# Order of the head-group D score matmuls, and the final layer-norm row split between ScalarE and VectorE

A Trainium2 kernel in raw Bass, reviewed for correctness before it was run.

## The reference

~~~python
import jax, jax.numpy as jnp
from jax import lax
import numpy as np
D_MODEL = 1024
BATCH = 1
SEQ = 256
DEPTH = 2
DEC_BATCH = 1
DEC_SEQ = 32
PAST_LEN = 128
CHUNK = 64
Q_BLOCK = 128
HEAD_DIM = 64
ROPE_THETA = 10000.0
N_HEADS_A = 4
N_KV_A = 2
WINDOW_A = 128
N_HEADS_B = 4
N_IDX_HEADS = 4
IDX_DIM = 64
TOPK_MAX = 256
N_HEADS_C = 4
N_HEADS_D = 4
Q_LORA = 256
KV_LORA = 128
NOPE_DIM = 64
ROPE_DIM = 32
V_DIM_D = 64
D_MIX = (N_HEADS_A + N_HEADS_B + N_HEADS_C) * HEAD_DIM + N_HEADS_D * V_DIM_D
D_FF = 2816
DN_ALPHA = (2 * DEPTH) ** 0.25
DN_BETA = (8 * DEPTH) ** -0.25
LN_EPS = 1e-5
RMS_EPS = 1e-6
IN_SPLITS = (
    N_HEADS_A * HEAD_DIM, N_KV_A * HEAD_DIM, N_KV_A * HEAD_DIM,
    N_HEADS_B * HEAD_DIM, HEAD_DIM, HEAD_DIM,
    N_IDX_HEADS * IDX_DIM, IDX_DIM, N_IDX_HEADS,
    N_HEADS_C * HEAD_DIM, N_HEADS_C * HEAD_DIM, N_HEADS_C * HEAD_DIM,
    Q_LORA, KV_LORA, ROPE_DIM,
)
D_IN = sum(IN_SPLITS)
kernel_name = 'hybrid_streaming_encoder_step'
def layer_norm(x, g, b):
    xf = x.astype(jnp.float32)
    mu = jnp.mean(xf, -1, keepdims=True)
    var = jnp.mean(jnp.square(xf - mu), -1, keepdims=True)
    return ((xf - mu) * lax.rsqrt(var + LN_EPS) * g + b).astype(x.dtype)
def rms_norm(x, g):
    xf = x.astype(jnp.float32)
    return (xf * lax.rsqrt(jnp.mean(xf * xf, -1, keepdims=True) + RMS_EPS) * g).astype(x.dtype)
def rope(x, pos):
    half = x.shape[-1] // 2
    inv = jnp.power(ROPE_THETA, -jnp.arange(half, dtype=jnp.float32) / half)
    ang = pos.astype(jnp.float32)[:, None] * inv[None, :]
    cos = jnp.cos(ang)[:, None, :]
    sin = jnp.sin(ang)[:, None, :]
    x1 = x[..., :half].astype(jnp.float32)
    x2 = x[..., half:].astype(jnp.float32)
    return jnp.concatenate([x1 * cos - x2 * sin, x2 * cos + x1 * sin], -1).astype(x.dtype)
def swiglu(x, w_gate, w_up, w_down):
    return (jax.nn.silu(x @ w_gate) * (x @ w_up)) @ w_down
def chunk_visible(q_pos, k_pos):
    return (k_pos // CHUNK)[None, :] <= (q_pos // CHUNK)[:, None]
def sweep_query_blocks(fn, q_args, q_pos):
    S = q_pos.shape[0]
    if S <= Q_BLOCK:
        return fn(*q_args, q_pos)
    nb = S // Q_BLOCK
    def blocks(a):
        return jnp.swapaxes(a.reshape((a.shape[0], nb, Q_BLOCK) + a.shape[2:]), 0, 1)
    xs = (tuple(blocks(a) for a in q_args), q_pos.reshape(nb, Q_BLOCK))
    out = lax.map(lambda z: fn(*z[0], z[1]), xs)
    out = jnp.swapaxes(out, 0, 1)
    return out.reshape((out.shape[0], S) + out.shape[3:])
def project(h, pos, w_in, g_cq, g_ckv, w_uq):
    B, S, _ = h.shape
    offs = np.cumsum(IN_SPLITS)[:-1].tolist()
    (qa, ka, va, qb, kb, vb, qi, ki, wi, qc, kc, vc, cq, ckv, kr) = jnp.split(h @ w_in, offs, axis=-1)
    qd = (rms_norm(cq, g_cq) @ w_uq).reshape(B, S, N_HEADS_D, NOPE_DIM + ROPE_DIM)
    qd = jnp.concatenate([qd[..., :NOPE_DIM], rope(qd[..., NOPE_DIM:], pos)], -1)
    return dict(
        qa=rope(qa.reshape(B, S, N_HEADS_A, HEAD_DIM), pos),
        ka=rope(ka.reshape(B, S, N_KV_A, HEAD_DIM), pos),
        va=va.reshape(B, S, N_KV_A, HEAD_DIM),
        qb=rope(qb.reshape(B, S, N_HEADS_B, HEAD_DIM), pos),
        kb=rope(kb.reshape(B, S, 1, HEAD_DIM), pos).reshape(B, S, HEAD_DIM),
        vb=vb,
        qi=rope(qi.reshape(B, S, N_IDX_HEADS, IDX_DIM), pos),
        ki=rope(ki.reshape(B, S, 1, IDX_DIM), pos).reshape(B, S, IDX_DIM),
        wi=wi * (N_IDX_HEADS * IDX_DIM) ** -0.5,
        qc=qc.reshape(B, S, N_HEADS_C, HEAD_DIM),
        kc=kc.reshape(B, S, N_HEADS_C, HEAD_DIM),
        vc=vc.reshape(B, S, N_HEADS_C, HEAD_DIM),
        qd=qd,
        ckv=rms_norm(ckv, g_ckv),
        kr=rope(kr.reshape(B, S, 1, ROPE_DIM), pos).reshape(B, S, ROPE_DIM),
    )
def sink_attend(q, k, v, sinks, mask):
    kv, g = q.shape[-3], q.shape[-2]
    s = jnp.einsum('...tkgd,...skd->...kgts', q, k).astype(jnp.float32) * HEAD_DIM ** -0.5
    if mask is not None:
        s = jnp.where(mask, s, -jnp.inf)
    sink = sinks.astype(jnp.float32).reshape(kv, g, 1, 1)
    m = jnp.maximum(jnp.max(s, -1, keepdims=True), sink)
    p = jnp.exp(s - m)
    p = p / (jnp.sum(p, -1, keepdims=True) + jnp.exp(sink - m))
    return jnp.einsum('...kgts,...skd->...tkgd', p.astype(v.dtype), v)
def swa_banded(q, k, v, sinks):
    B, S, H, D = q.shape
    nb, W, G = S // CHUNK, WINDOW_A // CHUNK, N_HEADS_A // N_KV_A
    qb = q.reshape(B, nb, CHUNK, N_KV_A, G, D)
    def band(x):
        xb = x.reshape(B, nb, CHUNK, N_KV_A, D)
        xp = jnp.pad(xb, ((0, 0), (W, 0), (0, 0), (0, 0), (0, 0)))
        return jnp.concatenate([xp[:, j:j + nb] for j in range(W + 1)], axis=2)
    src = jnp.arange(nb)[:, None] - W + jnp.arange(W + 1)[None, :]
    valid = jnp.repeat(src >= 0, CHUNK, axis=1)
    o = sink_attend(qb, band(k), band(v), sinks, valid[:, None, None, None, :])
    return o.reshape(B, S, H * D)
def dsa_block(q, qi, w, q_pos, k, v, ki, k_pos, topk):
    logits = jnp.einsum('bthd,bsd->bths', qi, ki)
    score = jnp.einsum('bths,bth->bts', jax.nn.relu(logits), w).astype(jnp.float32)
    score = jnp.where(chunk_visible(q_pos, k_pos), score, -jnp.inf)
    top_val, sel = lax.top_k(score, topk)
    valid = jnp.isfinite(top_val)
    gather = jax.vmap(lambda a, i: a[i])
    kg = gather(k, sel)
    vg = gather(v, sel)
    s = jnp.einsum('bthd,btkd->bhtk', q, kg).astype(jnp.float32) * HEAD_DIM ** -0.5
    s = jnp.where(valid[:, None], s, -jnp.inf)
    p = jax.nn.softmax(s, axis=-1)
    return jnp.einsum('bhtk,btkd->bthd', p.astype(vg.dtype), vg)
def sb_block(q, q_pos, k, v, k_pos):
    z = jnp.einsum('bthd,bshd->bhts', q, k).astype(jnp.float32) * HEAD_DIM ** -0.5
    causal = k_pos[None, :] < q_pos[:, None]
    log_beta = jax.nn.log_sigmoid(z)
    log_keep = jnp.where(causal, jax.nn.log_sigmoid(-z), 0.0)
    between = lax.cumsum(log_keep, axis=3, reverse=True) - log_keep
    a = jnp.where(causal, jnp.exp(log_beta + between), 0.0)
    return jnp.einsum('bhts,bshd->bthd', a.astype(v.dtype), v)
def mla_keys(ckv, kr, w_ukv):
    B, L, _ = ckv.shape
    kv = (ckv @ w_ukv).reshape(B, L, N_HEADS_D, NOPE_DIM + V_DIM_D)
    k = jnp.concatenate([kv[..., :NOPE_DIM],
                         jnp.broadcast_to(kr[:, :, None, :], (B, L, N_HEADS_D, ROPE_DIM))], -1)
    return k, kv[..., NOPE_DIM:]
def chunk_causal_attend(q, q_pos, k, v, k_pos):
    s = jnp.einsum('bthd,bshd->bhts', q, k).astype(jnp.float32) * (NOPE_DIM + ROPE_DIM) ** -0.5
    s = jnp.where(chunk_visible(q_pos, k_pos), s, -jnp.inf)
    p = jax.nn.softmax(s, axis=-1)
    return jnp.einsum('bhts,bshd->bthd', p.astype(v.dtype), v)
def mix_prompt(h, w_in, sinks, g_cq, g_ckv, w_uq, w_ukv, w_o):
    B, S, _ = h.shape
    pos = jnp.arange(S, dtype=jnp.int32)
    p = project(h, pos, w_in, g_cq, g_ckv, w_uq)
    o_a = swa_banded(p['qa'], p['ka'], p['va'], sinks)
    topk = min(TOPK_MAX, S // 4)
    o_b = sweep_query_blocks(
        lambda q, qi, w, qp: dsa_block(q, qi, w, qp, p['kb'], p['vb'], p['ki'], pos, topk),
        (p['qb'], p['qi'], p['wi']), pos)
    o_c = sweep_query_blocks(lambda q, qp: sb_block(q, qp, p['kc'], p['vc'], pos), (p['qc'],), pos)
    k_d, v_d = mla_keys(p['ckv'], p['kr'], w_ukv)
    o_d = sweep_query_blocks(lambda q, qp: chunk_causal_attend(q, qp, k_d, v_d, pos), (p['qd'],), pos)
    o = jnp.concatenate([o_a, o_b.reshape(B, S, -1), o_c.reshape(B, S, -1), o_d.reshape(B, S, -1)], -1) @ w_o
    state = (p['ka'][:, -WINDOW_A:], p['va'][:, -WINDOW_A:], p['kb'], p['vb'], p['ki'],
             p['kc'], p['vc'], p['ckv'], p['kr'])
    return o, state
def mix_step(h, caches, w_in, sinks, g_cq, g_ckv, w_uq, w_ukv, w_o):
    (c_ak, c_av, c_bk, c_bv, c_bi, c_ck, c_cv, c_dl, c_dr) = caches
    B, T, _ = h.shape
    P = c_bk.shape[1]
    pos = P + jnp.arange(T, dtype=jnp.int32)
    k_pos = jnp.arange(P + T, dtype=jnp.int32)
    p = project(h, pos, w_in, g_cq, g_ckv, w_uq)
    ka = jnp.concatenate([c_ak, p['ka']], 1)
    va = jnp.concatenate([c_av, p['va']], 1)
    qa = p['qa'].reshape(B, T, N_KV_A, N_HEADS_A // N_KV_A, HEAD_DIM)
    o_a = sink_attend(qa, ka, va, sinks, None).reshape(B, T, -1)
    kb = jnp.concatenate([c_bk, p['kb']], 1)
    vb = jnp.concatenate([c_bv, p['vb']], 1)
    ki = jnp.concatenate([c_bi, p['ki']], 1)
    topk = min(TOPK_MAX, (P + T) // 4)
    o_b = dsa_block(p['qb'], p['qi'], p['wi'], pos, kb, vb, ki, k_pos, topk)
    kc = jnp.concatenate([c_ck, p['kc']], 1)
    vc = jnp.concatenate([c_cv, p['vc']], 1)
    o_c = sb_block(p['qc'], pos, kc, vc, k_pos)
    k_d, v_d = mla_keys(jnp.concatenate([c_dl, p['ckv']], 1), jnp.concatenate([c_dr, p['kr']], 1), w_ukv)
    o_d = chunk_causal_attend(p['qd'], pos, k_d, v_d, k_pos)
    o = jnp.concatenate([o_a, o_b.reshape(B, T, -1), o_c.reshape(B, T, -1), o_d.reshape(B, T, -1)], -1) @ w_o
    state = (ka[:, -WINDOW_A:], va[:, -WINDOW_A:], p['kb'], p['vb'], p['ki'],
             p['kc'], p['vc'], p['ckv'], p['kr'])
    return o, state
def encoder_layer(h, mixer, ln_g, ln_b, f_gate, f_up, f_down):
    h = layer_norm(DN_ALPHA * h + 0.5 * swiglu(h, f_gate[0], f_up[0], f_down[0]), ln_g[0], ln_b[0])
    o, state = mixer(h)
    h = layer_norm(DN_ALPHA * h + o, ln_g[1], ln_b[1])
    h = layer_norm(DN_ALPHA * h + 0.5 * swiglu(h, f_gate[1], f_up[1], f_down[1]), ln_g[2], ln_b[2])
    return h, state
def setup_inputs(seed: int = 0) -> dict:
    key = jax.random.key(seed)
    ks = jax.random.split(key, 24)
    def nrm(k, shape, scale):
        return jax.random.normal(k, shape, jnp.float32) * scale
    win = min(WINDOW_A, PAST_LEN)
    return {
        'x_prompt': nrm(ks[0], (BATCH, SEQ, D_MODEL), 1.0),
        'x_sample': nrm(ks[1], (DEC_BATCH, DEC_SEQ, D_MODEL), 1.0),
        'cache_a_k': nrm(ks[2], (DEPTH, DEC_BATCH, win, N_KV_A, HEAD_DIM), 1.0),
        'cache_a_v': nrm(ks[3], (DEPTH, DEC_BATCH, win, N_KV_A, HEAD_DIM), 1.0),
        'cache_b_k': nrm(ks[4], (DEPTH, DEC_BATCH, PAST_LEN, HEAD_DIM), 1.0),
        'cache_b_v': nrm(ks[5], (DEPTH, DEC_BATCH, PAST_LEN, HEAD_DIM), 1.0),
        'cache_b_kidx': nrm(ks[6], (DEPTH, DEC_BATCH, PAST_LEN, IDX_DIM), 1.0),
        'cache_c_k': nrm(ks[7], (DEPTH, DEC_BATCH, PAST_LEN, N_HEADS_C, HEAD_DIM), 1.0),
        'cache_c_v': nrm(ks[8], (DEPTH, DEC_BATCH, PAST_LEN, N_HEADS_C, HEAD_DIM), 1.0),
        'cache_d_ckv': nrm(ks[9], (DEPTH, DEC_BATCH, PAST_LEN, KV_LORA), 1.0),
        'cache_d_krope': nrm(ks[10], (DEPTH, DEC_BATCH, PAST_LEN, ROPE_DIM), 1.0),
        'ln_g': 1.0 + nrm(ks[11], (DEPTH, 3, D_MODEL), 0.02),
        'ln_b': nrm(ks[12], (DEPTH, 3, D_MODEL), 0.02),
        'ffn_gate': nrm(ks[13], (DEPTH, 2, D_MODEL, D_FF), D_MODEL ** -0.5),
        'ffn_up': nrm(ks[14], (DEPTH, 2, D_MODEL, D_FF), D_MODEL ** -0.5),
        'ffn_down': nrm(ks[15], (DEPTH, 2, D_FF, D_MODEL), DN_BETA * D_FF ** -0.5),
        'w_in': nrm(ks[16], (DEPTH, D_MODEL, D_IN), D_MODEL ** -0.5),
        'attn_sinks': nrm(ks[17], (DEPTH, N_HEADS_A), 0.5),
        'g_cq': 1.0 + nrm(ks[18], (DEPTH, Q_LORA), 0.02),
        'g_ckv': 1.0 + nrm(ks[19], (DEPTH, KV_LORA), 0.02),
        'w_uq': nrm(ks[20], (DEPTH, Q_LORA, N_HEADS_D * (NOPE_DIM + ROPE_DIM)), Q_LORA ** -0.5),
        'w_ukv': nrm(ks[21], (DEPTH, KV_LORA, N_HEADS_D * (NOPE_DIM + V_DIM_D)), KV_LORA ** -0.5),
        'w_o': nrm(ks[22], (DEPTH, D_MIX, D_MODEL), DN_BETA * D_MIX ** -0.5),
    }
def reference(x_prompt, x_sample, cache_a_k, cache_a_v, cache_b_k, cache_b_v, cache_b_kidx,
              cache_c_k, cache_c_v, cache_d_ckv, cache_d_krope,
              ln_g, ln_b, ffn_gate, ffn_up, ffn_down, w_in, attn_sinks, g_cq, g_ckv, w_uq, w_ukv, w_o):
    hp, hs = x_prompt, x_sample
    states_p, states_s = [], []
    for l in range(DEPTH):
        mix_w = (w_in[l], attn_sinks[l], g_cq[l], g_ckv[l], w_uq[l], w_ukv[l], w_o[l])
        caches = (cache_a_k[l], cache_a_v[l], cache_b_k[l], cache_b_v[l], cache_b_kidx[l],
                  cache_c_k[l], cache_c_v[l], cache_d_ckv[l], cache_d_krope[l])
        norm_ffn = (ln_g[l], ln_b[l], ffn_gate[l], ffn_up[l], ffn_down[l])
        hp, st_p = encoder_layer(hp, lambda h: mix_prompt(h, *mix_w), *norm_ffn)
        hs, st_s = encoder_layer(hs, lambda h: mix_step(h, caches, *mix_w), *norm_ffn)
        states_p.append(st_p)
        states_s.append(st_s)
    (a_k_p, a_v_p, b_k_p, b_v_p, b_i_p, c_k_p, c_v_p, d_l_p, d_r_p) = [jnp.stack(z) for z in zip(*states_p)]
    (a_k_s, a_v_s, b_k_s, b_v_s, b_i_s, c_k_s, c_v_s, d_l_s, d_r_s) = [jnp.stack(z) for z in zip(*states_s)]
    return (hp, hs,
            a_k_p, a_v_p, b_k_p, b_v_p, b_i_p, c_k_p, c_v_p, d_l_p, d_r_p,
            a_k_s, a_v_s, b_k_s, b_v_s, b_i_s, c_k_s, c_v_s, d_l_s, d_r_s)
_drawn_inputs = setup_inputs
def setup_inputs(seed=0):
    import zlib
    import numpy as np
    out = dict(_drawn_inputs(seed))
    spreads = {}
    factors = {'cache_c_k': 4.801,
     'cache_d_krope': 3.36,
     'attn_sinks': 54.134,
     'g_cq': 8.0,
     'g_ckv': 2.867}
    for name, (base, spread) in spreads.items():
        noise = np.random.default_rng([zlib.crc32(name.encode()), seed]).standard_normal(out[name].shape)
        drawn = base * np.exp(spread * noise) if base else spread * noise
        out[name] = __import__('jax').numpy.asarray(drawn.astype(out[name].dtype))
    for name, factor in factors.items():
        out[name] = (out[name] * factor).astype(out[name].dtype)
    return out
~~~

## The kernel before

This version passed the check below.

Parts that the change does not touch are left out, as marked.

~~~python
from contextlib import ExitStack
import concourse.bass as bass
from concourse import mybir
ALU = mybir.AluOpType
ACT = mybir.ActivationFunctionType
F32 = mybir.dt.float32
F32R = mybir.dt.float32r
BF16 = mybir.dt.bfloat16
AX_X = mybir.AxisListType.X
P = 128
DEPTH = 2
D_MODEL, D_FF = 1024, 2816
SEQ, DEC, PAST = 256, 32, 128
TOK = SEQ + DEC
KEYS = TOK + PAST
SKEYS = PAST + DEC
KD = D_MODEL // P
KF = D_FF // P
HD = 64
Q_LORA, KV_LORA, ROPE_D = 256, 128, 32
V_A, V_B, V_C, W_I, V_R = 0, 128, 192, 448, 452
V_TOK = 484
STRIP = V_TOK // 4
TOPK_PROMPT, TOPK_SAMPLE = min(256, SEQ // 4), min(256, SKEYS // 4)
DN_ALPHA = (2 * DEPTH) ** 0.25
LN_EPS, RMS_EPS = 1e-5, 1e-6
HIDE = -1e30
TAKEN = -3e38
CH = 2048
GU_CHUNKS = KF
DOWN_SPLIT = (8, 8, 6)
DOWN_CHUNKS = 4 * len(DOWN_SPLIT)
FFN_CHUNKS = GU_CHUNKS + DOWN_CHUNKS
TM_CHUNKS, FM_CHUNKS = 2, 9
MIX_CHUNKS = TM_CHUNKS + FM_CHUNKS + 1
WO_CHUNKS = 4
FFN0_AT, MIX_AT = 0, FFN_CHUNKS
WO_AT = MIX_AT + MIX_CHUNKS
FFN1_AT = WO_AT + WO_CHUNKS
LAYER_CHUNKS = FFN1_AT + FFN_CHUNKS
TM_AT = MIX_AT + 2
POOL_LOW = tuple(range(WO_AT, FFN1_AT))
NRAW, NSPLIT = 3, 3
TURN, ALONE = 6, 4
TURNS = (GU_CHUNKS - ALONE) // TURN
assert TURNS * TURN + ALONE == GU_CHUNKS and TURN % NRAW == 0 and TURN % NSPLIT == 0
EARLY = (0, 1, 2, 3, 4)
EARLY_FFN, EARLY_MIX = 2, 2
BY_DVE = 3
ZW = SEQ + DEC + 2
# ... lines 51 to 66 left out
QI, QB, QA, QC = 0, 2, 4, 6
KI, KB, KA, CKV, KC, KR = 0, 1, 2, 3, 4, 6
FM_TILES = ((0, 1), (2, 3), (4, 5), (6, 7), (8, 9), (10, 11), (12,), (13,), (14,))
TILES, PAIRS = 15, 6
T_QI, T_KK, T_KA, T_KC, T_QC, T_QA, T_CQ, T_CKV, T_QB = 0, 2, 3, 4, 6, 8, 10, 12, 13
ROPES = ((T_QI, QI), (T_KK, None), (T_QA, QA), (T_QB, QB))
ROPED = 5
RUN = ("C", "A", "B", "D")
SOFT = ("A", "B", "D")
SCORES_AT = (2, 0, 4)
T_BANK = ((4, 5, 2, 3), (0, 1, 4, 5), (0, 1, 4, 5))
WO_ROW = {"A": 0, "B": 1, "C": 2, "D": 3}
D_SWAP = 3
TM_BANK = (2, 3, 6)
PV_BANK = (0, 4, 2, 0)
WO_PARTS = (("C", "A"), ("B", "D"))
SLOT = {"A": lambda h: h, "C": lambda h: h, "B": lambda h: 2 * (h % 2) + h // 2, "D": lambda h: 2 * (h % 2) + h // 2}
def tile_bank(t):
    return (0, 1, 4, 5, 7, 2)[t] if t < 6 else 7 - t % 2
def encoder_program(nc, weights, x_in, ln_gb, rms_g, sinks, k_cache, v_cache, tables, mats, masks, kr_tables,
                    out_y, out_k, out_ka, out_v, out_vs, out_va):
    ctx = ExitStack()
    with ctx:
# ... lines 90 to 167 left out
        ps = ctx.enter_context(nc.psum_tensor("ps", [P, 8, 512], F32))
# ... lines 169 to 174 left out
        m_blk0, m_a1, m_c1 = msk[:, 0:128], msk[:, 128:384], msk[:, 384:640]
        m_strict, id_bf = msk[:, 640:896], msk[:, 896:1024]
        rep_bf, _ = sb("rep_bf", [32, P], BF16, offset=max(ends))
        later_r, _ = sb("later_r", [P, P], F32R, offset=max(ends) + 256)
        def sem(name):
            return ctx.enter_context(nc.semaphore(name))
# ... lines 181 to 189 left out
        second_high, second_low = sem("second_high"), sem("second_low")
        high_ready = sem("high_ready")
        low_ready = sem("low_ready")
        chunk_used = sem("chunk_used")
        x_high_ready, x_low_ready = sem("x_high_ready"), sem("x_low_ready")
        h_ready = sem("h_ready")
        silu_ready, gated_ready = sem("silu_ready"), sem("gated_ready")
        hid_high_ready, hid_low_ready = sem("hid_high_ready"), sem("hid_low_ready")
        tile6_ready = sem("tile6_ready")
        z_ready = sem("z_ready")
        zsq_ready = sem("zsq_ready")
        zsq_added = sem("zsq_added")
        zsum_ready, zsqsum_ready = sem("zsum_ready"), sem("zsqsum_ready")
        all_squares_ready = sem("all_squares_ready")
        mean_ready, stat_ready = sem("mean_ready"), sem("stat_ready")
        zx_high_ready, zx_low_ready = sem("zx_high_ready"), sem("zx_low_ready")
        mean_copied = sem("mean_copied")
        columns_ready, half_low_ready = sem("columns_ready"), sem("half_low_ready")
        tokens_low_ready = sem("tokens_low_ready")
        tile_high_ready, tile_low_ready = sem("tile_high_ready"), sem("tile_low_ready")
        early_read, early_scaled = sem("early_read"), sem("early_scaled")
        msq_ready, var_ready = sem("msq_ready"), sem("var_ready")
        rstd_ready = sem("rstd_ready")
        centered, norm_ready = sem("centered"), sem("norm_ready")
        last_centered = sem("last_centered")
        values_copied = sem("values_copied")
        samples_read, rotary_copied = sem("samples_read"), sem("rotary_copied")
        half_ready, proj_copied = sem("half_ready"), sem("proj_copied")
        swapped, swap_read = sem("swapped"), sem("swap_read")
        rows_turned = [sem(f"rows_turned{r}") for r in range(4)]
        roped = sem("roped")
        squares_merged = sem("squares_merged")
        latent_squared, latent_summed = sem("latent_squared"), sem("latent_summed")
        latent_rstd_ready, latent_ready = sem("latent_rstd_ready"), sem("latent_ready")
        latent_high_ready, latent_low_ready = sem("latent_high_ready"), sem("latent_low_ready")
        d_projected = sem("d_projected")
        d_copied = sem("d_copied")
        logits_ready, relu_ready, scored = sem("logits_ready"), sem("relu_ready"), sem("scored")
        topk_done = sem("topk_done")
        scores_ready, max_ready, sink_ready = sem("scores_ready"), sem("max_ready"), sem("sink_ready")
        exp1_ready, exp_ready, probs_ready = sem("exp1_ready"), sem("exp_ready"), sem("probs_ready")
        transposed = sem("transposed")
        t_copied_act, t_copied_dve = sem("t_copied_act"), sem("t_copied_dve")
        c_scores_ready, c_log_ready = sem("c_scores_ready"), sem("c_log_ready")
        softplus_ready = sem("softplus_ready")
        c_high_ready, c_low_ready = sem("c_high_ready"), sem("c_low_ready")
        kr_roped, kr_projected, kr_copied, k_shared = sem("kr_roped"), sem("kr_projected"), sem("kr_copied"), sem("k_shared")
        c_sum_ready, c_weights_ready = sem("c_sum_ready"), sem("c_weights_ready")
        weighted_ready = sem("weighted_ready")
# ... lines 239 to 249 left out
        def down_bank(q):
            return (6, 4)[q % 2]
        def turned(r):
            return cq_x[:, :, :] if r == 1 else relu_l[:, 0:2 * TOK].rearrange("p (j t) -> p j t", j=2)
        def rotated_at(r):
# ... lines 255 to 287 left out
        def turn_blocks(eng, r):
            for b in range(4):
                other = b + 1 - 2 * (b % 2)
                eng.dma_start(turned(r)[32 * b:32 * b + 32], rope_x[32 * other:32 * other + 32, r % 2, :, :])\
                    .then_inc(rows_turned[r], 16)
        block = ctx.enter_context(nc.Block())
        @block.sync
        def _(sp):
            def load(l, local, m):
# ... lines 297 to 300 left out
                if c >= NRAW:
                    sp.wait_ge(low_ready, TURN * m + (c - NRAW + 1))
                if local in (TM_AT + NRAW, TM_AT + NRAW + 1):
                    sp.wait_ge(samples_read, 2 * l + local - TM_AT - NRAW + 1)
                sp.dma_start(raw[:, local % NRAW, 0:n], src).then_inc(raw_landed[c % NRAW], 16)
            def turn_rows(l, r):
                sp.wait_ge(proj_copied, TILES * l + rotated_at(r))
                if r == 2:
                    sp.wait_ge(scored, 3 * l + 1)
                if r == 3:
                    sp.wait_ge(roped, ROPED * l + 3)
                turn_blocks(sp, r)
            for pair in range(4):
                sp.dma_start(first_part(raw[:, 0, :], pair), first_part(weights[0, 0], pair)).then_inc(first_landed[pair], 16)
                sp.dma_start(hT[:, 2 * pair:2 * pair + 2, :], x_in[:, 2 * pair:2 * pair + 2, :]).then_inc(x_landed[pair], 16)
            for pair in range(4):
                sp.dma_start(first_part(raw[:, 1, :], pair), first_part(weights[0, 1], pair))\
                    .then_inc(second_landed[pair] if pair < 3 else raw_landed[1], 16)
            for l in range(DEPTH):
                local = 2 * int(l == 0)
                while local < LAYER_CHUNKS:
                    if local in (FFN0_AT + ALONE, FFN1_AT + ALONE):
                        with sp.Fori(0, TURNS) as m:
                            for u in range(TURN):
                                load(l, local + u, m)
                        local += TURNS * TURN
                    else:
                        if local == TM_AT + NRAW:
                            turn_rows(l, 1)
                        if local == WO_AT:
                            turn_rows(l, 2)
                        if local == WO_AT + 3:
                            turn_rows(l, 3)
                        load(l, local, 0)
                        local += 1
            for pair in range(4):
                sp.wait_ge(h_ready, KD * (3 * DEPTH - 1) + 2 * pair + 2)
                sp.dma_start(out_y[:, 2 * pair:2 * pair + 2, :], hT[:, 2 * pair:2 * pair + 2, :]).then_inc(y_stored, 16)
            sp.wait_ge(y_stored, 4 * 16)
        @block.gpsimd
        def _(pool):
            pool.wait_ge(raw_landed[1], 16)
            for dst, src in ((tab, tables), (mat, mats), (gb, ln_gb), (rg, rms_g), (snk, sinks), (kr_tab, kr_tables)):
                pool.dma_start(dst[:], src).then_inc(const_landed, 16)
            pool.dma_start(msk[:, 0:1024], masks[:, 0:1024]).then_inc(const_landed, 16)
            pool.dma_start(rep_bf[:, :], masks[0:32, 1024:1152]).then_inc(const_landed, 16)
            links = [0]
            def link(ins):
                links[0] += 1
                ins.then_inc(pool_link, 1)
                pool.wait_ge(pool_link, links[0])
            def square_sums(n):
                for q in (1, 2):
                    pool.wait_ge(zsq_ready, 5 * n + q + 1)
                    pool.tensor_tensor(zsqsum[:, :, :], zsqsum[:, :, :], zsq[:, :, :], ALU.add).then_inc(zsq_added, 1)
                    pool.wait_ge(zsq_added, squares_added(n, q))
                ins = pool.tensor_tensor(zsqsum[:, 0, :], zsqsum[:, 0, :], zsqsum[:, 1, :], ALU.add)
                if n % 3 == 1:
                    ins.then_inc(zsqsum_ready, 1)
                    return
                link(ins)
                pool.wait_ge(zsq_ready, 5 * n + 4)
                pool.tensor_tensor(zsqsum[:, 0, :], zsqsum[:, 0, :], zsq[:, 0, :], ALU.add).then_inc(zsqsum_ready, 1)
            def low(l, local):
                c = l * LAYER_CHUNKS + local
# ... lines 366 to 402 left out
        def _(pe):
# ... lines 404 to 519 left out
            def center_last():
                for j in range(BY_DVE, KD):
# ... lines 522 to 525 left out
                    pe.matmul(out, ident, minus_mean[:, :], start=False, stop=True, skip_group_check=True)\
                        .then_inc(last_centered, 1)
            def early_tile(n, k):
                c = next_chunks(n)
# ... lines 530 to 583 left out
            def scores(l, s, slots, hidden1, hidden0, samples):
# ... lines 585 to 597 left out
                for out, m in masked([(hidden1[0](b1 + g), hidden1[1]) for g in range(2)]):
                    mm = pe.matmul(out, id_bf, m, start=False, stop=True, skip_group_check=True)
                mm.then_inc(scores_ready, 1)
                for out, m in masked([(hidden0[0](b0 + g), hidden0[1]) for g in range(2)]):
                    mm = pe.matmul(out, id_bf, m, start=False, stop=True, skip_group_check=True)
                if SOFT[s] == "B":
                    pe.matmul(ps[:, b0, 256:416], rep_bf[:, :], hide_b[0:32, 384:544], start=False, stop=False,
                              skip_group_check=True)
                q, k = samples
                pe.matmul(ps[:, b0, 256:384], q, k[:, TOK:KEYS], start=False, stop=True, skip_group_check=True)
                mm = pe.matmul(ps[:, b0, 384:416], q, k[:, SEQ:TOK], start=False, stop=True, skip_group_check=True)
                mm.then_inc(scores_ready, 1)
            def scores_d():
                b1, b0 = SCORES_AT[2], SCORES_AT[2] + 2
                slots = [(i, g) for i in range(2) for g in range(2)]
                nope = [(qn[head(g), i, :], kn[head(g), i, :]) for i, g in slots]
                turned = [(qd_rot[32 * h:32 * h + 32, :], kT[32 * h:32 * h + 32, KR, :]) for h in (2 * i + g for i, g in slots)]
                def window_d(pairs, of):
                    for (i, g), (q, k) in zip(slots, pairs):
                        if i in of:
                            mm = pe.matmul(ps[:, b1 + g, 256 * i:256 * i + 256], q[:, 128:256], k[:, 0:256],
                                           start=(pairs is nope and i == 0), stop=(pairs is turned), skip_group_check=True)
                    return mm
                def first_d(pairs, of):
                    for (i, g), (q, k) in zip(slots, pairs):
                        if i in of:
                            mm = pe.matmul(ps[:, b0 + g, 128 * i:128 * i + 128], q[:, 0:128], k[:, 0:128],
                                           start=(pairs is nope and i == 0), stop=(pairs is turned), skip_group_check=True)
                    return mm
                window_d(nope, (0, 1))
                first_d(nope, (0, 1))
                window_d(turned, (0,))
                first_d(turned, (0,))
                for out, m in masked([(last_chunk(b1 + g), m_c1[:, 192:256]) for g in range(2)] +
                                     [(second_chunk(b0 + g), m_blk0[:, 64:128]) for g in range(2)]):
                    mm = pe.matmul(out, id_bf, m, start=False, stop=True, skip_group_check=True)
                link(mm)
                window_d(turned, (1,)).then_inc(scores_ready, 1)
                first_d(turned, (1,))
                for pairs, last in ((nope, False), (turned, True)):
                    for lo, hi, keys in ((256, 384, slice(TOK, KEYS)), (384, 416, slice(SEQ, TOK))):
                        for (i, g), (q, k) in zip(slots, pairs):
                            rows = 32 * (2 * g + i)
                            mm = pe.matmul(ps[rows:rows + 32, b0, lo:hi], q[:, SEQ:TOK], k[:, keys],
                                           start=False, stop=last, skip_group_check=True)
                mm.then_inc(scores_ready, 1)
            def bcast(m, n):
                return m.rearrange("p (o k) -> p o k", o=1).to_broadcast([P, n, m.shape[-1]])
            def transposes(l, s):
                pe.wait_ge(probs_ready, 3 * l + s + 1)
                pr = prob[:, s % 2, :]
                for g in range(4):
                    bank = T_BANK[s][g]
                    if SOFT[s] == "B" and g == 0:
                        pe.wait_ge(part_added, 4 * l + 1)
                    if SOFT[s] == "B" and g == 2:
                        pe.wait_ge(exp1_ready, 3 * l + 3)
                    if g < 3:
                        for h in range(4):
                            src = pr[:, 128 * h:128 * h + 128] if g == 0 else \
                                pr[:, 512 + 256 * h + 128 * (g - 1):512 + 256 * h + 128 * g]
                            mm = pe.transpose(ps[:, bank, 128 * h:128 * h + 128], src, ident)
                    else:
# ... lines 661 to 721 left out
            ONE, OTHER, BOTH = range(0, 2), range(2, 4), range(0, 4)
# ... lines 723 to 765 left out
            def mixer(l):
# ... lines 767 to 800 left out
                def sample_tokens():
                    pe.wait_ge(h_ready, KD * event)
                    for k in range(KD):
                        w = chunk(TM_AT + k // 4)[0].rearrange("p (k n) -> p k n", k=4)[:, k % 4, :]
# ... lines 805 to 942 left out
        def _(act):
# ... lines 944 to 1002 left out
            def early_high(n, j):
                if n in EARLY:
                    act.activation(zx_high[:, j, 0:TOK], z[:, j, :], ACT.Copy,
                                   scale=gb[:, n // 3, n % 3, 0, j:j + 1]).then_inc(zx_high_ready, 1)
            def early_columns(n):
                return act.activation(zx_high[:, :, TOK:ZW].rearrange("p k c -> p c k"), gb[:, n // 3, n % 3, :, :], ACT.Copy)
            def square(n, q):
                act.wait_ge(z_ready, 5 * n + q + 1)
# ... lines 1011 to 1022 left out
                else:
# ... lines 1024 to 1040 left out
                    early_high(n, 2 * q + 1)
            def normed(n, first, end):
                for j in range(first, end):
                    act.wait_ge(norm_ready, KD * n + j + 1)
                    act.activation(hT[:, j, :], z[:, j, :], ACT.Identity,
                                   bias=gb[:, n // 3, n % 3, 1, j:j + 1]).then_inc(h_ready, 1)
            def norm(n):
                l, which = n // 3, n % 3
                act.wait_ge(mean_ready, n + 1)
                act.activation(msq[:, :], stat_banks(n)[0], ACT.Square, scale=1.0 / D_MODEL).then_inc(msq_ready, 1)
                act.activation(minus_mean[:, :], stat_banks(n)[0], ACT.Copy, scale=-1.0 / D_MODEL).then_inc(mean_copied, 1)
                if n in EARLY:
                    high_until(next_chunks(n) + NSPLIT)
                act.wait_ge(var_ready, n + 1)
                link(act.activation(rstd[:, :], var[:, :], ACT.Ln))
                act.activation(rstd[:, :], rstd[:, :], ACT.Exp, scale=-0.5).then_inc(rstd_ready, 1)
                if n < 3 * DEPTH - 1:
                    for j in range(1, KD):
                        act.wait_ge(norm_ready, KD * n + j + 1)
                        act.activation(x_high[:, j, :], z[:, j, :], ACT.Identity,
                                       bias=gb[:, l, which, 1, j:j + 1]).then_inc(x_high_ready, 1)
                        if which > 0 and j == 4:
                            act.preload_act_table_set("silu_and_others")
                        if j == (3 if which == 0 else 6):
                            high_until(next_chunks(n) + NSPLIT + 1)
                    high_until(next_chunks(n) + NSPLIT + (n in EARLY))
                normed(n, 0, KD if which > 0 else 4)
                if n in EARLY and which > 0:
                    high_until(next_chunks(n) + NSPLIT + 2)
            def softmax(l, s, scale):
                b1, b0 = SCORES_AT[s], SCORES_AT[s] + 2
                pr, neg, total = prob[:, s % 2, :], neg_m[:, s % 2, :], sums[:, s % 2, :]
                act.wait_ge(max_ready, 2 * (3 * l + s) + 1)
                for h in range(4):
                    ins = act.activation(pr[:, 512 + 256 * h:768 + 256 * h], ps[:, b1 + h // 2, 256 * (h % 2):256 * (h % 2) + 256],
                                         ACT.Exp, bias=neg[:, h:h + 1], scale=scale, accum_out=total[:, h:h + 1])
                ins.then_inc(exp1_ready, 1)
                act.wait_ge(max_ready, 2 * (3 * l + s + 1))
                for h in range(4):
                    act.activation(pr[:, 128 * h:128 * h + 128], ps[:, b0 + h // 2, 128 * (h % 2):128 * (h % 2) + 128],
                                   ACT.Exp, bias=neg[:, 4 + h:5 + h], scale=scale, accum_out=total[:, 4 + h:5 + h])
                if s == 0:
                    act.wait_ge(sink_ready, l + 1)
                    act.activation(sink_e[:, :], top_s[:, :], ACT.Exp)
                act.activation(pr[:, 1536:1696], ps[:, b0, 256:416], ACT.Exp, bias=neg[:, 8:9], scale=scale,
                               accum_out=total[:, 8:9]).then_inc(exp_ready, 1)
            def copy_t(l, s):
                for g in ((0, 1, 2) if s == 0 else (0, 2)):
                    act.wait_ge(transposed, 4 * (3 * l + s) + g + 1)
                    if g == 0 and s > 0:
                        act.wait_ge(weighted_ready, 4 * l + s + 1)
# ... lines 1092 to 1100 left out
            def mixer(l):
# ... lines 1102 to 1128 left out
                high_until(base + 5)
                act.wait_ge(h_ready, KD * 3 * l + 4)
                act.wait_ge(x_low_ready, KD * (3 * l + 2))
                to_rope(1, 0)
# ... lines 1133 to 1228 left out
            for pair in range(4):
# ... lines 1230 to 1233 left out
                for j in (2 * pair, 2 * pair + 1):
                    act.activation(x_high[:, j, :], hT[:, j, :], ACT.Copy).then_inc(x_high_ready, 1)
            for pair in range(4):
                act.wait_ge(second_landed[pair] if pair < 3 else raw_landed[1], 16)
# ... lines 1238 to 1247 left out
        def _(dve):
# ... lines 1249 to 1285 left out
            def ffn(l, i):
# ... lines 1287 to 1304 left out
                def early_gate():
# ... lines 1306 to 1320 left out
                    dve.scalar_tensor_tensor(out=gated[:, 0, :], in0=gated[:, 0, :], scalar=shift[:, 1, 1:2],
                                             in1=silu_g[:, 0, :], op0=ALU.add, op1=ALU.mult).then_inc(gated_ready, 1)
                for t in range(ALONE):
                    if f > 0 and t == 0:
# ... lines 1325 to 1339 left out
            def residual(n, q, used, after):
# ... lines 1341 to 1347 left out
                for tiles in ((2 * q, 2),) if q < 3 else ((6, 1), (7, 1)):
# ... lines 1349 to 1354 left out
                    if n % 3 == 1:
                        dve.tensor_tensor(zt, zt, out, ALU.add).then_inc(z_ready, 1)
                    else:
                        dve.scalar_tensor_tensor(out=zt, in0=hT[:, at_:at_ + count, :], scalar=DN_ALPHA,
                                                 in1=out, op0=ALU.mult, op1=ALU.add).then_inc(z_ready, 1)
                    if at_ == 6:
                        dve.wait_ge(z_ready, 5 * n + 4)
# ... lines 1362 to 1366 left out
                    if at_ == 7 and sums_whole(n):
                        dve.wait_ge(z_ready, 5 * (n + 1))
                        dve.tensor_tensor(zsum[:, 0, :], zsum[:, 0, :], z[:, 7, :], ALU.add).then_inc(zsum_ready, 1)
                        dve.wait_ge(zsqsum_ready, n + 1)
                        dve.wait_ge(zsq_ready, 5 * (n + 1))
# ... lines 1372 to 1386 left out
                if q == 2:
                    link(dve.tensor_tensor(zsum[:, 0, :], zsum[:, 0, :], zsum[:, 1, :], ALU.add))
                if n % 3 != 1:
                    early_low(n, q)
            def early_columns(n):
                dve.tensor_tensor(zx_low[:, :, TOK:ZW].rearrange("p k c -> p c k"), gb[:, n // 3, n % 3, :, :],
                                  zx_high[:, :, TOK:ZW].rearrange("p k c -> p c k").bitcast(F32), ALU.subtract)
            def early_low(n, q):
                if n not in EARLY:
                    return
                l, which = n // 3, n % 3
                if n == q == 0:
                    dve.wait_ge(const_landed, 8 * 16)
                if q == 0 and which != 1:
                    dve.wait_ge(zx_high_ready, KD * early_before(n) + 1)
                    early_columns(n)
                for j in (2 * q, 2 * q + 1):
                    dve.wait_ge(zx_high_ready, KD * early_before(n) + j + 1)
                    dve.scalar_tensor_tensor(out=zx_low[:, j, 0:TOK], in0=z[:, j, :], scalar=gb[:, l, which, 0, j:j + 1],
                                             in1=zx_high[:, j, 0:TOK].bitcast(F32), op0=ALU.mult,
                                             op1=ALU.subtract).then_inc(zx_low_ready, 1)
            def norm(n):
                l, which = n // 3, n % 3
                def center(j):
                    dve.tensor_tensor(z[:, j, :], minus_mean[:, :], z[:, j, :], ALU.add).then_inc(centered, 1)
                def scale(j):
                    if n in EARLY or j < BY_DVE:
                        dve.wait_ge(centered, KD * n + j + 1)
                        x = z[:, j, :]
                    else:
                        dve.wait_ge(last_centered, j - BY_DVE + 1)
                        x = ps[:, last_bank(j), 0:TOK]
                    dve.scalar_tensor_tensor(out=z[:, j, :], in0=x, scalar=gb[:, l, which, 0, j:j + 1],
                                             in1=rstd[:, :], op0=ALU.mult, op1=ALU.mult).then_inc(norm_ready, 1)
                def high_first():
                    if n == 3 * DEPTH - 1:
                        return
                    dve.wait_ge(norm_ready, KD * n + 1)
                    dve.tensor_scalar(x_high[:, 0, :], z[:, 0, :], gb[:, l, which, 1, 0:1], None, ALU.add)                       .then_inc(x_high_ready, 1)
                def low(j):
                    if n == 3 * DEPTH - 1:
                        return
                    dve.wait_ge(x_high_ready, KD * (n + 1) + j + 1)
                    dve.scalar_tensor_tensor(out=x_low[:, j, :], in0=z[:, j, :], scalar=gb[:, l, which, 1, j:j + 1],
                                             in1=x_high[:, j, :].bitcast(F32), op0=ALU.add,
                                             op1=ALU.subtract).then_inc(x_low_ready, 1)
                dve.wait_ge(msq_ready, n + 1)
                dve.wait_ge(stat_ready, n + 1)
                link(dve.scalar_tensor_tensor(out=var[:, :], in0=stat_banks(n)[1], scalar=1.0 / D_MODEL, in1=msq[:, :],
                                              op0=ALU.mult, op1=ALU.subtract))
                dve.tensor_scalar(var[:, :], var[:, :], 0.0, LN_EPS, ALU.max, ALU.add).then_inc(var_ready, 1)
                dve.wait_ge(mean_copied, n + 1)
                center(0)
                center(1)
                if n in EARLY:
                    low_half(next_chunks(n) + 2, 0, half_low_ready)
                dve.wait_ge(rstd_ready, n + 1)
                scale(0)
                high_first()
                if n not in EARLY:
                    for j in range(2, BY_DVE):
                        center(j)
                    for j in range(1, KD):
                        scale(j)
                    return
                low(0)
                scale(1)
                for j in range(2, KD):
                    center(j)
                    if j > 2:
                        low(j - 2)
                    scale(j)
                    if n in EARLY and j == (3 if which == 0 else 4):
                        low_half(next_chunks(n) + 2, 1)
                low(KD - 2)
                low(KD - 1)
            def key_rotation(l):
                for rows in (slice(32, 64), slice(64, 128)):
                    ins = dve.memset(v_tok[rows, 2, V_R:V_TOK], 0.0)
                link(ins)
                dve.wait_ge(values_copied, 3 * l + 2)
                dve.wait_ge(rotary_copied, l + 1)
                x = v_tok[:, :, V_R:V_TOK].rearrange("p b (h n) -> p b h n", h=2)
                cos, sin = kr_tab[:, 0, :, :], kr_tab[:, 1, :, :]
                for h in range(2):
                    dve.tensor_tensor(kr_a[:, :, h, :], x[:, :, h, :], cos, ALU.mult)
                for h in range(2):
                    ins = dve.tensor_tensor(kr_b[:, :, h, :], x[:, :, 1 - h, :], sin, ALU.mult)
                link(ins)
                dve.tensor_tensor(kr_t[:, :, 0, :], kr_a[:, :, 0, :], kr_b[:, :, 0, :], ALU.subtract)
                dve.tensor_tensor(kr_t[:, :, 1, :], kr_a[:, :, 1, :], kr_b[:, :, 1, :], ALU.add).then_inc(kr_roped, 1)
            def rope_cos(r):
                return qn[:, :, :] if r == 1 else rope_a[:, :, :]
            def rope_first(l, r):
                dve.wait_ge(proj_copied, TILES * l + rotated_at(r))
                if r == 0:
                    dve.wait_ge(h_ready, KD * (3 * l + 1))
                link(dve.tensor_tensor(rope_cos(r), rope_x[:, r % 2, :, :],
                                       tab[:, 0, 1:2, :].to_broadcast([P, 2, TOK]), ALU.mult))
            def rope_rest(l, r):
                dve.wait_ge(rows_turned[r], turned_count(l))
                link(dve.tensor_tensor(rope_b[:, :, :], turned(r),
                                       tab[:, 1, 1:2, :].to_broadcast([P, 2, TOK]), ALU.mult))
                if r == 3:
                    out_low(l, 1)
                tile = ROPES[r][1]
                if tile is None:
                    cos = rope_cos(r)
                    dve.tensor_tensor(kT[0:64, KI, 0:TOK], cos[0:64, 0, :], rope_b[0:64, 0, :], ALU.add)
                    dve.tensor_tensor(kT[64:128, KB, 0:TOK], cos[64:128, 0, :], rope_b[64:128, 0, :], ALU.add)
                    ins = dve.tensor_tensor(kT[:, KA, 0:TOK], cos[:, 1, :], rope_b[:, 1, :], ALU.add)
                else:
                    if r >= 2:
                        for g in range(2):
                            rows = slice(64 * g, 64 * g + 64)
                            dve.tensor_tensor(qs[rows, r - 2, 64 * g:64 * g + 64].rearrange("p (i t) -> p i t", i=2),
                                              rope_a[rows, :, SEQ:TOK], rope_b[rows, :, SEQ:TOK], ALU.add)
                    ins = dve.tensor_tensor(qT[:, tile:tile + 2, :], rope_a[:, :, :], rope_b[:, :, :], ALU.add)
                ins.then_inc(roped, 1)
                dve.wait_ge(roped, ROPED * l + (2, 1, 3, 4)[r])
            def rope_d(l):
# ... lines 1508 to 1511 left out
                dve.wait_ge(swap_read, l + 1)
                dve.tensor_tensor(qd_rot[:, :], rope_a[:, 0, :], rope_b[:, 0, :], ALU.add).then_inc(roped, 1)
            s_blk1, s_rest = score[:, 0:256], score[:, 256:416]
            s_blk0, s_smp = s_rest[64:128, 0:128], s_rest[0:32, :]
# ... lines 1516 to 1552 left out
            def largest(l, s, scale):
                b1, b0 = SCORES_AT[s], SCORES_AT[s] + 2
                sk, neg = snk[:, l, :], neg_m[:, s % 2, :]
                def bound(cols):
# ... lines 1557 to 1560 left out
                    return dve.tensor_scalar(neg[:, cols], top_s[:, cols], -scale, None, ALU.mult)
                dve.wait_ge(scores_ready, 2 * (3 * l + s) + 1)
                link(dve.reduce_max(top_s[:, 0:4], ps[:, b1:b1 + 2, :].rearrange("p b (h k) -> p (b h) k", h=2), AX_X))
                bound(slice(0, 4)).then_inc(max_ready, 1)
                if s == 0:
                    out_low(l, 0)
                dve.wait_ge(scores_ready, 2 * (3 * l + s + 1))
                dve.reduce_max(top_s[:, 4:8], ps[:, b0:b0 + 2, 0:256].rearrange("p b (i k) -> p b i k", i=2), AX_X)
                link(dve.reduce_max(top_s[:, 8:9], ps[:, b0, 256:416], AX_X))
                bound(slice(4, 9)).then_inc(max_ready, 1)
                if s == 0:
                    dve.wait_ge(max_ready, 2 * (3 * l + s + 1))
                    dve.tensor_tensor(top_s[:, :], sk, neg, ALU.add).then_inc(sink_ready, 1)
            def divide(l, s):
                dve.wait_ge(exp_ready, 3 * l + s + 1)
# ... lines 1576 to 1612 left out
            def mixer(l):
# ... lines 1614 to 1643 left out
                for half in range(2):
                    heads = slice(2 * half, 2 * half + 2)
                    dve.scalar_tensor_tensor(out=c_z[:, heads, :], in0=ps[:, 2 + 2 * half:4 + 2 * half, 0:448], scalar=0.0,
                                             in1=c_z[:, heads, :], op0=ALU.max, op1=ALU.add).then_inc(softplus_ready, 1)
                choose(8, 9)
                for half in range(2):
# ... lines 1650 to 1653 left out
                dve.wait_ge(latent_squared, 2 * l + 1)
                dve.tensor_tensor(cq_sq[:, 0, :], cq_sq[:, 0, :], cq_sq[:, 1, :], ALU.add).then_inc(squares_merged, 1)
                choose(9, 10)
                choose(10, 11)
# ... lines 1658 to 1835 left out
def kernel(**inputs):
# ... lines 1837 to 1852 left out
    k_cache = np.stack([np.tile(bi, (1, 2, 1)), np.tile(bk, (1, 2, 1)), ka, ins["cache_d_ckv"][:, 0].transpose(0, 2, 1),
                        kc[:, 0:128], kc[:, 128:256], np.tile(kr, (1, 4, 1))], 2)
# ... lines 1855 to 1862 left out
    args = [nc.dram_tensor(k, v.shape, mybir.dt.from_np(v.dtype), kind="ExternalInput").ap() for k, v in arrays.items()]
    args += [nc.dram_tensor(k, s, F32, kind="ExternalOutput").ap() for k, s in outs.items()]
# ... lines 1865 to 1881 left out
~~~

## The change

The change shortens two serial stretches. In `scores_d` the mask matmuls move directly behind the no-position products, and the rotary products of all four heads then run as one group, so TensorE no longer stops for a semaphore round trip. In the last layer norm VectorE adds the bias of row 7 itself while ScalarE finishes rows 0 to 6. The final store waits for both engines.

~~~diff
--- before.py
+++ after.py
@@ -210,9 +210,9 @@
         early_read, early_scaled = sem("early_read"), sem("early_scaled")
         msq_ready, var_ready = sem("msq_ready"), sem("var_ready")
         rstd_ready = sem("rstd_ready")
         centered, norm_ready = sem("centered"), sem("norm_ready")
-        last_centered = sem("last_centered")
+        last_centered, last_row_ready = sem("last_centered"), sem("last_row_ready")
         values_copied = sem("values_copied")
         samples_read, rotary_copied = sem("samples_read"), sem("rotary_copied")
         half_ready, proj_copied = sem("half_ready"), sem("proj_copied")
         swapped, swap_read = sem("swapped"), sem("swap_read")
@@ -333,9 +333,11 @@
                             turn_rows(l, 3)
                         load(l, local, 0)
                         local += 1
             for pair in range(4):
-                sp.wait_ge(h_ready, KD * (3 * DEPTH - 1) + 2 * pair + 2)
+                sp.wait_ge(h_ready, KD * (3 * DEPTH - 1) + min(2 * pair + 2, KD - 1))
+                if pair == 3:
+                    sp.wait_ge(last_row_ready, 1)
                 sp.dma_start(out_y[:, 2 * pair:2 * pair + 2, :], hT[:, 2 * pair:2 * pair + 2, :]).then_inc(y_stored, 16)
             sp.wait_ge(y_stored, 4 * 16)
         @block.gpsimd
         def _(pool):
@@ -625,16 +627,13 @@
                                            start=(pairs is nope and i == 0), stop=(pairs is turned), skip_group_check=True)
                     return mm
                 window_d(nope, (0, 1))
                 first_d(nope, (0, 1))
-                window_d(turned, (0,))
-                first_d(turned, (0,))
                 for out, m in masked([(last_chunk(b1 + g), m_c1[:, 192:256]) for g in range(2)] +
                                      [(second_chunk(b0 + g), m_blk0[:, 64:128]) for g in range(2)]):
-                    mm = pe.matmul(out, id_bf, m, start=False, stop=True, skip_group_check=True)
-                link(mm)
-                window_d(turned, (1,)).then_inc(scores_ready, 1)
-                first_d(turned, (1,))
+                    pe.matmul(out, id_bf, m, start=False, stop=False, skip_group_check=True)
+                window_d(turned, (0, 1)).then_inc(scores_ready, 1)
+                first_d(turned, (0, 1))
                 for pairs, last in ((nope, False), (turned, True)):
                     for lo, hi, keys in ((256, 384, slice(TOK, KEYS)), (384, 416, slice(SEQ, TOK))):
                         for (i, g), (q, k) in zip(slots, pairs):
                             rows = 32 * (2 * g + i)
@@ -1063,9 +1062,9 @@
                             act.preload_act_table_set("silu_and_others")
                         if j == (3 if which == 0 else 6):
                             high_until(next_chunks(n) + NSPLIT + 1)
                     high_until(next_chunks(n) + NSPLIT + (n in EARLY))
-                normed(n, 0, KD if which > 0 else 4)
+                normed(n, 0, 4 if which == 0 else KD - (n == 3 * DEPTH - 1))
                 if n in EARLY and which > 0:
                     high_until(next_chunks(n) + NSPLIT + 2)
             def softmax(l, s, scale):
                 b1, b0 = SCORES_AT[s], SCORES_AT[s] + 2
@@ -1447,8 +1446,11 @@
                     for j in range(2, BY_DVE):
                         center(j)
                     for j in range(1, KD):
                         scale(j)
+                    dve.wait_ge(norm_ready, KD * (n + 1))
+                    dve.tensor_scalar(hT[:, KD - 1, :], z[:, KD - 1, :], gb[:, l, which, 1, KD - 1:KD], None,
+                                      ALU.add).then_inc(last_row_ready, 1)
                     return
                 low(0)
                 scale(1)
                 for j in range(2, KD):
~~~

## The check

The check is the build for the chip, then a run in the instruction-level simulator with its race detector on. The run must end, and the outputs must be finite and agree with the reference within bounds. The ways it can end:

A. it passes
B. a data race: two accesses to the same memory (SBUF, PSUM or DRAM) that nothing orders, a PSUM bank conflict among them
C. a semaphore race: a wait that different increments can meet, or an increment or clear that is not ordered with a wait and can change what the wait sees
D. deadlock or hang: instructions wait on each other for ever, whether the build finds the cycle, the simulator stops, or the run times out
E. NaN or inf turns up in an output or on the way
F. wrong values: finite, but they differ from the reference by more than the check allows
G. a read of memory that was never written or still holds another tile's data, or an access out of bounds
H. the build refuses the kernel: no space, an operand or instruction that the hardware rules do not allow, or a check of the builder such as low-precision accumulation
I. the chip stops the program with an error

## The review, before the run

**Riskiest: the rotary matmuls in `scores_d`.** The operands are `qd_rot[32 * h:32 * h + 32, :]` and `kT[32 * h:32 * h + 32, KR, :]` with `h = 2 * i + g`. Each matmul therefore has K=32 and sits on array rows 32h. The window output is `ps[:, b1 + g, 256 * i:...]` with b1 = 4, over all 128 partitions.

The new `window_d(turned, (0, 1))` issues, in order:
- h=0: rows 0–31 into bank 4, columns 0:256
- h=1: rows 32–63 into bank 5, columns 0:256
- h=2: rows 64–95 into bank 4, columns 256:512
- h=3: rows 96–127 into bank 5, columns 256:512

All four use the same tiling mode, 32 rows by 128 columns, and no wait stands between them. The Trainium skill's "TensorE: Matmul & The Clock Gate" says that matmuls on distinct row groups run concurrently, starting about 4 ns apart. Its page "PSUM — Partial Sum Buffer" says that two row tiles of one mode writing the same bank and quadrant collide, that software must order them, and that disjoint columns in a bank do not help two engines. So h=0 and h=2 meet in bank 4, and h=1 and h=3 in bank 5. `first_d(turned, (0, 1))` repeats this in banks 6 and 7.

The old code avoided exactly this. It ran `turned` with `(0,)`, where rows 0 and 32 reach banks 4, 5, 6 and 7 once each. It then ran the masks and `link(mm)`, and only then `(1,)`. TensorE cannot read PSUM, so a TensorE wait on its own matmul has little purpose except separating array tiles. The `of` argument existed only for this split.

Other placements follow the same rule. The `nope` products have K=64, and head g always goes to bank b1+g or b0+g, so one bank sees one row tile. The sample products use output rows `32 * (2 * g + i)`, so `nope` row tiles keep to their own quadrants and each `turned` head has its own quadrant.

The moved masks do not help. They precede all four rotary products and separate only `nope` from `turned`.

**PSUM values.** `start` is still set only for `nope` with i=0, so each bank is cleared once. The masks accumulate on written columns. Adding -1e30 before the rotary term instead of after it gives the same hidden score. `stop=False` on the masks is followed by `turned` with `stop=True` over the same columns. Numerically safe.

**`scores_ready`.** There are still two increments per call, on the last window matmul and on the last sample matmul. `largest` reads banks 4 and 5 after the first and banks 6 and 7 after the second. Matmuls complete in program order, so the masks are covered. Counts unchanged.

**`link` counter.** `link` was used as a running counter. Dropping one increment and its wait together leaves no orphan.

**`h_ready`.** For n=5, `normed` covers rows 0 to 6, so the semaphore ends at 40+7=47. SP waits for 42, 44, 46 and 47. No hang. Other n keep 4 or 8 rows as before.

**`hT` row 7.** VectorE waits `norm_ready` 48, which it reaches itself after the eight `scale` calls; then it writes. SP waits `last_row_ready` 1 before the pair-3 DMA. The earlier read of `hT` in `residual` finished long before, because the statistics, `rstd` and `norm_ready` all derive from its result `z`. ScalarE no longer writes row 7 in this norm. Safe.

**Operands.** `gb[:, l, which, 1, KD - 1:KD]` is a [128,1] scalar in the form `high_first` already uses. The branch `if n not in EARLY` runs only for n=5, so `last_row_ready` has exactly one increment. Shapes are legal.

**Least trust:** `window_d(turned, (0, 1))` and `first_d(turned, (0, 1))`. The remaining doubt is whether the simulator's race detector distinguishes TensorE row tiles. The removed split and wait suggest that it does.

A 0.27, B 0.63, C 0.02, D 0.01, E 0.01, F 0.03, G 0.01, H 0.01, I 0.01

Forecast: B

## The result

The version failed with a data race.

~~~text
PsumBankConflict: PSUM bank conflict (core 0): PE WRITE(ps) and the earlier PE WRITE(ps) both use PSUM bank 4, partitions 0-31, and nothing orders them: the earlier instruction is PE instruction #2230 and engine PE is only synchronized with PE instructions through #2202. PSUM collision: two Tensor Engine matmuls from different row tiles (stationary operands at SBUF partitions 0 and 64, tiling mode 32x128) write the same PSUM bank quadrant (partitions 0-127 and 0-127) without ordering. The PE array runs different row tiles of one tiling mode concurrently; on trn2 this is NRT error 1004 (PSUM_COLLISION) at 4 or more fp32 columns per matmul and silently wrong sums at 1-2 columns. Order the two with a semaphore wait, or put them on different banks. (neuron-cc's scheduler fences such pairs, in a pass concourse does not run; Tile serializes the accesses to each PSUM bank.)
Prior Instruction I-2659 :  PE Matmult out=[dt.float32@ps_set+2048:[[4096, 128], [1, 256]]] in=[dt.float32@kT_86_set+2496:[[2912, 32], [1, 256]], dt.float32@qd_rot_89_set+128:[[288, 32], [1, 128]]] start_tensor_calc=False stop_tensor_calc=True tile_size=(32, 128) tile_position=(0, 0) 
Current Instruction I-2661 :  PE Matmult out=[dt.float32@ps_set+2304:[[4096, 128], [1, 256]]] in=[dt.float32@kT_86_set+188864:[[2912, 32], [1, 256]], dt.float32@qd_rot_89_set+18560:[[288, 32], [1, 128]]] start_tensor_calc=False stop_tensor_calc=True tile_size=(32, 128) tile_position=(64, 0) 
~~~

## The repair

A later version passed the same check. Against the failing version:

~~~diff
--- before.py
+++ after.py
@@ -625,20 +625,22 @@
                         if i in of:
                             mm = pe.matmul(ps[:, b0 + g, 128 * i:128 * i + 128], q[:, 0:128], k[:, 0:128],
                                            start=(pairs is nope and i == 0), stop=(pairs is turned), skip_group_check=True)
                     return mm
                 window_d(nope, (0, 1))
                 first_d(nope, (0, 1))
                 for out, m in masked([(last_chunk(b1 + g), m_c1[:, 192:256]) for g in range(2)] +
                                      [(second_chunk(b0 + g), m_blk0[:, 64:128]) for g in range(2)]):
                     pe.matmul(out, id_bf, m, start=False, stop=False, skip_group_check=True)
-                window_d(turned, (0, 1)).then_inc(scores_ready, 1)
-                first_d(turned, (0, 1))
+                window_d(turned, (0,))
+                link(first_d(turned, (0,)))
+                window_d(turned, (1,)).then_inc(scores_ready, 1)
+                first_d(turned, (1,))
                 for pairs, last in ((nope, False), (turned, True)):
                     for lo, hi, keys in ((256, 384, slice(TOK, KEYS)), (384, 416, slice(SEQ, TOK))):
                         for (i, g), (q, k) in zip(slots, pairs):
                             rows = 32 * (2 * g + i)
                             mm = pe.matmul(ps[rows:rows + 32, b0, lo:hi], q[:, SEQ:TOK], k[:, keys],
                                            start=False, stop=last, skip_group_check=True)
                 mm.then_inc(scores_ready, 1)
             def bcast(m, n):
                 return m.rearrange("p (o k) -> p o k", o=1).to_broadcast([P, n, m.shape[-1]])
~~~

## Why

**The fault.** `scores_d` now issues `window_d(turned, (0, 1)).then_inc(scores_ready, 1)` and `first_d(turned, (0, 1))`, with no wait between heads. In `turned`, each operand is cut as `qd_rot[32 * h:32 * h + 32, :]` and `kT[32 * h:32 * h + 32, KR, :]` with h = 2i+g. Each head therefore has a contraction of 32 rows and occupies its own row tile of the array.

The output goes to `ps[:, b1 + g, 256 * i:256 * i + 256]` over all 128 partitions. The bank depends only on g and the row tile on both i and g. With b1 = 4, heads 0 and 2 both write bank 4, from rows 0 and 64. Heads 1 and 3 both write bank 5, from rows 32 and 96.

**How the message follows.** A bank holds 512 fp32 columns, so bank 4 starts at column 2048.
- The prior instruction writes at `ps_set+2048` with `tile_position=(0, 0)`. Its operands are `kT` at 2496 = 6·416 (KR = 6, KEYS = 416) and `qd_rot` at 128. That is head 0, queries 128:256.
- The current instruction writes at `ps_set+2304`, which is bank 4, column 256, with `tile_position=(64, 0)`. Its `kT` offset is 188864 = 64·2912 + 2496, and its `qd_rot` offset is 18560 = 64·288 + 128. That is head 2, same queries.

Both have `tile_size=(32, 128)`. The array runs different row tiles of one mode concurrently. PE was synchronized only through its instruction #2202, while head 0's matmul is #2230. Disjoint columns do not help, because the conflict is counted per bank and quadrant.

The version before ran heads 0 and 1 as `(0,)`, then the masks with `link(mm)`, then heads 2 and 3 as `(1,)`. The change moved the masks ahead of all four rotary products of each call and dropped the link, which removed the separation.

**The repair.** These lines remove the fault: `window_d(turned, (0,))`, `link(first_d(turned, (0,)))`, `window_d(turned, (1,))`, `first_d(turned, (1,))`. Before the link, heads 0 and 1 use banks 4 and 5 for the window and 6 and 7 for the first block, one row tile per bank. The link hangs on the last of those four matmuls. Matmuls complete in program order, so waiting for it covers all four. Heads 2 and 3 then enter the same banks. One link serves both pairs of calls.

This is a cure: the two writes are really ordered by a completion wait. It also restores a semaphore wait inside `scores_d`, as the version before had.

**What has nothing to do with it.** The repaired version keeps the early masks with `stop=False`, and the whole row-7 part: `last_row_ready`, the shortened `normed` range, the VectorE add and SP's waits. It passes, so none of these was at fault.

**Not settled.** The run stopped at bank 4. By the same arithmetic heads 1 and 3 would meet in bank 5, and `first_d(turned, (0, 1))` would repeat both meetings in banks 6 and 7; not run. The body of PE's `link` is left out above; GpSimd's attaches an increment and waits for the running count. A link between the two `window_d` halves alone, with `first_d` left whole, would by the same rule still conflict in banks 6 and 7; not run.

## On a chip

It would do harm on a chip: the Trainium skill's page "PSUM — Partial Sum Buffer" reports that two TensorE writes from different row tiles of one tiling mode into one bank and quadrant raise `PSUM_COLLISION`, error 1004, at 4 or more fp32 columns. These matmuls write 256 columns each in the window and 128 each in the first block. This rests on that page and the tool message; this kernel was not run on a chip.

## The review in hindsight

The review was right in both letter and place. The deciding step was to list the four rotary products with array rows and output bank side by side, which gave "So h=0 and h=2 meet in bank 4". The tool named that same pair, at positions 0 and 64.

Two further steps held up. The review asked why TensorE would wait on its own matmul, and read the removed `link(mm)` as "separating array tiles" rather than as a stall. It also observed that the moved masks "separate only `nope` from `turned`", so they could not stand in for the wait.

The remaining doubt, whether the race detector tells row tiles apart, could not be closed from the code and was stated as such. The parts it called safe, the row-7 split and the earlier masks, stayed in the version that passed. No real flaw.

## What to carry to other kernels

When a change regroups matmuls with a contraction below 128 rows, list for each one the array rows of its operands and the PSUM bank and quadrants of its output. Two different row tiles of one tiling mode may not write the same bank and quadrant unless a semaphore wait for the earlier one's completion or an explicit drain stands between them, even at disjoint columns. Before deleting a wait of TensorE on its own matmul, check whether it separates such tiles; issue order within the engine does not replace it.
